# A change to a kernel

A Trainium2 kernel in raw Bass. Each change is traced through the code before it is run; then its result is given, and at the end why.

## The inputs

From the reference program:

~~~python
D_MODEL = 1024
BATCH = 1
SEQ = 256
DEPTH = 4
N_MIXERS = 3
N_SUBLAYERS = 3
N_MOD = 3
Q_BLOCK = 128
LN_EPS = 1e-5
RMS_EPS = 1e-6
DEEPNORM_ALPHA = (2.0 * DEPTH) ** 0.25
DEEPNORM_BETA = (8.0 * DEPTH) ** -0.25
FFN_HIDDEN = ((8 * D_MODEL // 3 + 255) // 256) * 256
FFN_RES_WEIGHT = 0.5
MLA_HEADS = D_MODEL // 128
MLA_Q_RANK = 3 * D_MODEL // 8
MLA_KV_RANK = D_MODEL // 4
MLA_NOPE_DIM = 128
MLA_ROPE_DIM = 64
MLA_V_DIM = 128
ROPE_THETA = 10000.0
DIFF_HEAD_DIM = 64
DIFF_HEADS = D_MODEL // (2 * DIFF_HEAD_DIM)
LAMBDA_STD = 0.1
SSM_INNER = 2 * D_MODEL
SSM_HEAD_DIM = 64
SSM_HEADS = SSM_INNER // SSM_HEAD_DIM
SSM_STATE = 128
SSM_GROUPS = 4
SSM_CONV = 4
SSM_CHUNK = 128
SSM_CONV_DIM = SSM_INNER + 2 * SSM_GROUPS * SSM_STATE
N_MLA_LAYERS = (DEPTH + 2) // 3
N_DIFF_LAYERS = (DEPTH + 1) // 3
N_SSM_LAYERS = DEPTH // 3
DEPTH_2 = 1
N_MEM = 256
GN_EPS = 1e-5
ATT_HEADS = 8
ATT_HEAD_DIM = 64
ATT_WIDTH = ATT_HEADS * ATT_HEAD_DIM
ROT_DIM = ATT_HEAD_DIM // 4
def setup_inputs(seed=0):
    out = dict(first_inputs(seed))
    for name, value in second_inputs(seed + 1).items():
        if name != "x":
            out[name + "_2"] = value
    return out
def setup_inputs(seed=0):
    import zlib
    import numpy as np
    out = dict(_drawn_inputs(seed))
    spreads = {}
    factors = {'mla_q_norm_g': 8.0,
     'mla_kv_norm_g': 8.0,
     'diff_lambda_q': 8.0,
     'diff_lambda_k': 8.0,
     'diff_subln_g': 8.0,
     'ssm_conv_b': 8.0,
     'ssm_d_skip': 8.0,
     'ssm_norm_g': 8.0,
     'ret_gn_g_2': 2.854}
    for name, (base, spread) in spreads.items():
        noise = np.random.default_rng([zlib.crc32(name.encode()), seed]).standard_normal(out[name].shape)
        drawn = base * np.exp(spread * noise) if base else spread * noise
        out[name] = __import__('jax').numpy.asarray(drawn.astype(out[name].dtype))
    for name, factor in factors.items():
        out[name] = (out[name] * factor).astype(out[name].dtype)
    return out
~~~

## The kernel

This version passes the check below. Parts that the changes do not touch are left out, as marked.

~~~python
import math
from contextlib import ExitStack
import numpy as np
import concourse.bass as bass
from concourse import mybir
F32 = mybir.dt.float32
F32R = mybir.dt.float32r
I32 = mybir.dt.int32
ACT = mybir.ActivationFunctionType
ALU = mybir.AluOpType
AX = mybir.AxisListType.X
ds = bass.ds
P = 128
D = 1024
DC = D // P
S = 256
ST = S // P
DEPTH = 4
SUB = 3
# ... lines 20 to 29 left out
MODU = 3 * D // 2
TWO_PI = 2 * math.pi
MLA_H, MLA_ROPE, QR, KVR = 8, 64, 384, 256
# ... lines 33 to 35 left out
def constants():
# ... lines 37 to 66 left out
    def tables(width, rot, theta):
        half = rot // 2
# ... lines 69 to 95 left out
        at, o = {}, 0
# ... lines 97 to 108 left out
def column(name, at=0):
# ... lines 110 to 136 left out
        self.kind, self.args = kind, args
        self.n = n
        self.lin = {}
# ... lines 140 to 142 left out
class Plan:
    def __init__(self, steps):
        self.steps, self.total = [], {}
        self.mods = SUB * DEPTH
# ... lines 147 to 150 left out
        self.lin = 0
# ... lines 152 to 174 left out
    def linear(self, st, name, loads, units=(1, 2), pairs=1):
# ... lines 176 to 180 left out
        st.lin[name] = g
# ... lines 182 to 207 left out
    def plan_xatt(self, st, w):
        self.cols(st, "q", w["q"], 0, D)
        self.cols(st, "k", w["kv"], 0, D)
        self.cols(st, "v", w["kv"], D, 2 * D)
# ... lines 212 to 215 left out
    def plan_mla(self, st, s, w):
        self.linear(st, "latent", [[("cols", w["in"], 0)], [("cols", w["in"], 256)],
                                   [("part", w["in"], 512, 0, 192), ("part", w["in"], 640, 192, 64)]])
        self.linear(st, "q", [[("q_up", w["q"], h, k) for k in range(3)] + [("q_up_rope", w["q"], h, k) for k in range(3)]
                              for h in range(0, MLA_H, 2)], (1, 1))
        self.linear(st, "kv", [[("rows2", w["kv"], h)] for h in range(0, MLA_H, 4)], (2, 2), pairs=2)
        self.project(st, w["out"], DC)
SEMS = sorted({k for v in SIGNALS.values() for k in v})
def walk(eng, g, turn, first=2, last=0):
    rounds = (g.n - first - last) // 4
    if rounds < 2:
        first, rounds = g.n, 0
    elif not last:
        first = g.n - 4 * rounds
    for i in range(first):
        turn(i, None)
    if rounds:
        with eng.Fori(0, rounds) as it:
            for i in range(first, first + 4):
                turn(i, it)
        for i in range(first + 4 * rounds, g.n):
            turn(i, None)
def program(nc, plan, A, out, first, second):
    steps = plan.steps
    NB = len(plan.blocks)
    ctx = ExitStack()
    with ctx:
        def sem(name):
            return ctx.enter_context(nc.semaphore(name))
# ... lines 245 to 247 left out
        def at(name, shape, offset, dt=F32):
            assert base <= offset and offset + 4 * int(np.prod(shape[1:])) <= base + 4 * 53200 - 64
            return nc.alloc_sbuf_tensor_at(name, shape, dt, offset=offset)
        def room(nbytes):
            o = top[0]
            top[0] += (nbytes + 31) // 32 * 32
            return o
        raw = [at(f"raw{i}", [P, SLOT], room(4 * SLOT)) for i in range(RAW)]
        whi = [at(f"whi{i}", [P, SLOT], room(4 * SLOT), F32R) for i in range(2)]
        wlo = [at(f"wlo{i}", [P, SLOT], room(4 * SLOT), F32R) for i in range(2)]
        o_ah, o_al, o_hh, o_hl = room(4 * FC * S), room(4 * FC * S), room(4 * DC * S), room(4 * DC * S)
        A_hi, A_lo = at("A_hi", [P, FC, S], o_ah, F32R), at("A_lo", [P, FC, S], o_al, F32R)
        H_hi, H_lo = at("H_hi", [P, DC, S], o_hh, F32R), at("H_lo", [P, DC, S], o_hl, F32R)
        ax = at("ax", [P, DC, S], room(4 * DC * S))
        o_z = room(4 * DC * S)
        z = at("z", [P, DC, S], o_z)
        o_hf = room(4 * DC * S)
        hf = at("hf", [P, DC, S], o_hf)
        o_s1 = room(4 * 16 * S)
        o_mod = room(4 * 2 * MODU)
        mod_w = at("mod_w", [P, 2, MODU], o_mod)
        crow = at("crow", [DC, P], room(4 * P))
        mod_first = [mod_w[:, 0, :], mod_w[:, 1, :]]
        mod_first += [at(f"mod_first{i}", [P, MODU], o)[:, :] for i, o in enumerate(
            (o_hh, o_hh + 4 * MODU, o_s1, o_s1 + 4 * MODU, o_ah + 4 * ST * D, o_ah + 4 * ST * D + 4 * MODU))]
        mod_acc = at("mod_acc", [P, 2, MODU], room(4 * 2 * MODU))
        K1 = at("K1", [P, first[2]], room(4 * first[2]))
        V = at("V", [P, VCOLS], room(4 * VCOLS))
        cond = at("cond", [P, DC], room(32))
        modc = at("modc", [P, 24], room(96))
        G1, B1, G2, B2, gw = (at(k, [P, DC], room(32)) for k in ("G1", "B1", "G2", "B2", "gw"))
        t8 = at("t8", [P, 2, DC], room(64))
        std = at("std", [P, 2, S], room(8 * S))
# ... lines 281 to 287 stand in the diff
        rows = at("rows", [P, 8, P], o_al)
        x_in = at("x_in", [P, ST, D], o_ah)
        x_out = at("x_out", [P, ST, D], o_s1)
        posi = at("posi", [P, S], o_al + 8192, I32)
# ... lines 292 to 302 left out
        stat = at("stat", [P, 4, 16], room(256))
# ... lines 304 to 318 left out
        dtb, alog = at("dtb", [P, SSM_H], room(128)), at("alog", [P, SSM_H], room(128))
        skiprow, dskip = at("skiprow", [P, SSM_H], room(128)), at("dskip", [P, 16], room(64))
# ... lines 321 to 323 left out
        assert 4 * second[2] + 4 * ST * D <= 8 * 2 * MODU
        assert top[0] <= base + 4 * 53200 - 64, top[0]
        ps = ctx.enter_context(nc.psum_tensor("ps", [P, 8, 512], F32))
        def kc(name, lo=0, hi=None):
            o, w = first[1][name]
            return K1[:, o + lo:o + (w if hi is None else hi)]
        def kc2(name, lo=0, hi=None):
            o, w = second[1][name]
            return K2[:, o + lo:o + (w if hi is None else hi)]
# ... lines 333 to 346 left out
        w_loaded = [sem(f"w_loaded{i}") for i in range(RAW)]
        w_hi, w_lo = sem("w_hi"), sem("w_lo")
        products = sem("products")
        banks_free = [sem("banks_free0"), sem("banks_free1")]
# ... lines 351 to 358 stand in the diff
            x = A[name]
            while len(x.shape) > 1:
                x = x.rearrange("a b -> (a b)") if len(x.shape) == 2 else x.rearrange("a b c -> a (b c)")
            return x.rearrange("(r p) -> r p", p=P)
        def init_loads():
# ... lines 364 to 371 left out
            for i in range(DEPTH):
# ... lines 373 to 383 left out
        def _(sp):
# ... lines 385 to 410 left out
            def load(b, it=None):
                if b >= RAW:
                    sp.wait_ge(w_lo, 2 * (b - RAW + 1) if it is None else 2 * (b - RAW + 1) + 8 * it)
                for kind, *a in plan.blocks[b]:
                    if kind == "cols":
                        w, c = a
                        a = [w, ds(c if it is None else it * 512 + c, 256)]
                    elif kind == "out":
                        w, j = a
                        a = [w, ds(2 * j if it is None else it * 8 + 2 * j, 2)]
                    sp.dma_start(*view(kind, b % RAW, *a)).then_inc(w_loaded[b % RAW], 16)
            def load_mod(sub, k, half, it=None):
                u = 16 * sub + 2 * k + half
                if u >= 2:
                    sp.wait_ge(mod_used, u - 1 if it is None else u - 1 + 2 * it)
                w = A["w_mod"][sub // SUB][:, sub % SUB * 3 * D + half * MODU:][:, 0:MODU]
                row = k * P if it is None else it * P + k * P
                sp.dma_start(mod_w[:, half, :], w[ds(row, P), :]).then_inc(mod_loaded[half], 16)
            for st in steps:
                if st.kind == "init":
# ... lines 431 to 433 left out
                    for u in range(2 * DC):
# ... lines 435 to 440 left out
                        if u >= ring:
                            sp.wait_ge(mod_used, u - ring + 1)
                        w = A["w_mod"][0][u // 2 * P:u // 2 * P + P, u % 2 * MODU:u % 2 * MODU + MODU]
                        sp.dma_start(mod_first[u % ring], w).then_inc(first_loaded[u % ring], 16)
                if st.kind == "ffn":
                    nxt = st.args[0] + 1
                    mods = nxt < min(SUB * DEPTH, plan.mods)
                    def turn_in(i, it):
                        if g.b + i >= 2:
                            load(g.b + i, it)
                        if mods and i >= 2 and i % 2:
                            load_mod(nxt, (i - 2) // 4, (i - 2) // 2 % 2, it)
                    g = st.lin["in"]
                    peeled = 6 if g.b < RAW else 2
                    walk(sp, g, turn_in, peeled)
                    def turn_out(i, it):
                        load(g.b + i, it)
                        if mods and i in (1, 3):
                            load_mod(nxt, 6, i // 2, it)
                    for half in range(2 * mods):
                        load_mod(nxt, 5, half)
                    g = st.lin["out"]
                    walk(sp, g, turn_out, 1, 2)
                    if st.args[0] == SUB * DEPTH - 1:
# ... lines 465 to 467 left out
                if st.kind in ("mla", "diff", "ssm", "hyb", "xatt"):
                    nxt = st.args[0] + 1 if st.kind not in ("hyb", "xatt") else 10 ** 6
                    todo = [(nxt, k, half) for k in range(DC) for half in range(2)] if nxt < plan.mods else []
# ... lines 471 to 478 stand in the diff
                if st.kind == "store":
                    sp.wait_ge(s["out_ready"], st.n["out_ready"] + 1)
                    sp.dma_start(out[0].rearrange("(t p) d -> p t d", p=P), x_out[:, :, :]).then_inc(stored, 16)
                    sp.wait_ge(stored, 16)
        @block.gpsimd
# ... lines 484 to 507 stand in the diff
            def link(ins):
                step[0] += 1
                ins.then_inc(act_step, 1)
                act.wait_ge(act_step, step[0])
            def copy(dst, src):
                return nc.scalar.activation(dst, src, ACT.Copy)
            def convert(b, it=None, upb=0):
                if b >= NB:
                    return
                act.wait_ge(w_loaded[b % RAW], plan.load_at[b] if it is None else plan.load_at[b] + 16 * it)
                for h in range(2):
                    if b >= 2:
                        u = plan.used[b - 2][h]
                        act.wait_ge(products, u if it is None else 4 * upb * it + u)
                    copy(whi[b % 2][:, h * HALF:(h + 1) * HALF], raw[b % RAW][:, h * HALF:(h + 1) * HALF]).then_inc(w_hi, 1)
# ... lines 523 to 532 left out
            def attend(n, heads, scale, kind):
                maps = 2 if kind == "diff" else 1
                full = kind == "xatt"
                width = 512 if full else CW
                tiles = ((0, S), (S, 2 * S)) if full else ((0, P), (P, CW))
                def exps(h):
                    act.wait_ge(s["maxed"], n["maxed"] + h + 1)
                    for m in range(maps):
                        for t, (a, b) in enumerate(tiles):
                            src = ps[:, 4 + h % 2, a:b] if full else prob[:, h % 4, m * width + a:m * width + b]
                            i = nc.scalar.activation(prob[:, h % 4, m * width + a:m * width + b], src, ACT.Exp,
                                                     bias=stat[:, h % 4, 4 + 2 * m + t:5 + 2 * m + t], scale=scale,
                                                     accum_out=None if kind == "dilated" else stat[:, h % 4, 8 + 2 * m + t:9 + 2 * m + t])
                    i.then_inc(s["exped"], 1)
                def turned(h):
                    act.wait_ge(s["turned"], n["turned"] + h + 1)
                    if h >= 2:
                        act.wait_ge(s["mixed"], n["mixed"] + h - 1)
                    copy(probT[:, h % 2, 0:width], ps[:, turned_bank(h), 0:width]).then_inc(s["turned_out"], 1)
                def rounded(h):
                    act.wait_ge(s["mixed"], n["mixed"] + h + 1)
                    if kind == "xatt":
                        copy(H_hi[:, 2 * h:2 * h + 2, :], ps[:, mixed_bank(h), :].rearrange("p (c n) -> p c n", c=2)).then_inc(s["mixed_hi"], 1)
                    else:
                        copy(H_hi[:, h, :], ps[:, mixed_bank(h), 0:S]).then_inc(s["mixed_hi"], 1)
                for i in range(heads + 4):
                    if i < heads:
                        exps(i)
                    if 2 <= i < heads + 2:
                        turned(i - 2)
                    if i >= 4 and kind in ("mla", "xatt"):
                        rounded(i - 4)
            def act_init(st, n):
                act.wait_ge(s["c_turned"], 1)
                nc.scalar.activation(cond[:, :], ps[:, 3, 0:DC], ACT.Silu).then_inc(s["cond_ready"], 1)
# ... lines 568 to 579 left out
                nc.scalar.activation(cosm[:, :], ang[:, 1, :], ACT.Sin, bias=kc("misc", 3, 4), scale=-1.0).then_inc(s["rope_sin"], 1)
                convert(0)
                convert(1)
                split_h(n)
            def act_ln(st, n):
# ... lines 585 to 590 left out
                nc.scalar.activation(std[:, 0, :], ps[:, 5, 0:S], ACT.Sqrt, bias=kc("misc", 1, 2), scale=1.0 / D).then_inc(s["std"], 1)
# ... lines 592 to 598 left out
            def act_ffn(st, n):
                g = st.lin["in"]
                def gate(i, it=None):
                    p = g.p + i
                    u = g.l + 2 * (i + 1)
                    act.wait_ge(products, u if it is None else 8 * it + u)
                    nc.scalar.activation(sg[:, i // 2 % 2], ps[:, bank(p):bank(p) + 2, 0:S], ACT.Silu)\
                        .then_inc(banks_free[p % 2], 1)
                def product_hi(j, it=None):
                    p = g.p + 2 * j + 1
                    v = plan.free_val[p]
                    act.wait_ge(banks_free[p % 2], v if it is None else 2 * it + v)
# ... lines 611 to 621 left out
            def projected(st):
                g = st.lin["out"]
                walk(act, g, lambda i, it: None if it is None and i == g.n - 1 else convert(g.b + i + 2, it, 2), 1, 2)
            def finish(g):
                convert(g.b + g.n + 1)
            def act_mla(st, n):
                g = st.lin["latent"]
                for j in range(3):
                    convert(g.b + j + 2)
                    evacuate(g, j, lat[:, 2 * j:2 * j + 2, :])
                    act.wait_ge(banks_free[(g.p + j) % 2], plan.free_val[g.p + j])
# ... lines 633 to 665 left out
            def fin_stats(n, i, scale, eps):
                act.wait_ge(s["fin_sum"], n["fin_sum"] + i + 1)
                nc.scalar.activation(z[:, 2 * i:2 * i + 2, :], ps[:, 4 + i, :].rearrange("p (c n) -> p c n", c=2), ACT.Sqrt,
                                     bias=kc("misc", eps, eps + 1), scale=scale).then_inc(s["fin_std"], 1)
# ... lines 670 to 685 left out
            def act_ssm(st, n):
                linear_evac(st.lin["z"], lambda j: Z[:, 2 * j:2 * j + 2, :], ACT.Silu)
                g = st.lin["xbc"]
                for j in range(g.n):
                    p = g.p + j
                    convert(g.b + j + 2)
                    act.wait_ge(banks_free[p % 2], plan.free_val[p])
# ... lines 693 to 722 left out
            def act_hyb(st, n):
# ... lines 724 to 729 left out
                attend(n, 8, 64.0 ** -0.5, "dilated")
# ... lines 731 to 739 left out
                projected(st)
            def act_mem(st, n):
# ... lines 742 to 745 left out
                nc.scalar.activation(tiny[:, 10:12], tiny[:, 8:10], ACT.Sqrt, bias=kc("misc", 2, 3), scale=1.0 / D).then_inc(s["mem_std"], 1)
            def act_xatt(st, n):
# ... lines 748 to 754 left out
                attend(n, XH, 256.0 ** -0.5, "xatt")
                projected(st)
            def act_pre(st, n):
# ... lines 758 to 763 left out
                nc.scalar.activation(std[:, 0, :], ps[:, 5, 0:S], ACT.Sqrt, bias=kc("misc", 2, 3), scale=1.0 / D).then_inc(s["std"], 1)
                split_h(n)
            def act_post(st, n):
# ... lines 767 to 775 left out
                nc.scalar.activation(std[:, 0, :], ps[:, 5, 0:S], ACT.Sqrt, bias=kc("misc", 2, 3), scale=1.0 / D).then_inc(s["std"], 1)
# ... lines 777 to 779 left out
            for st in steps:
                {"init": act_init, "ln": act_ln, "ln_last": act_ln, "ffn": act_ffn, "mla": act_mla, "diff": act_diff, "ssm": act_ssm,
# ... lines 782 to 784 left out
        def _(dve):
            step = [0]
            def link(ins):
                step[0] += 1
                ins.then_inc(dve_step, 1)
                dve.wait_ge(dve_step, step[0])
            tt, ts, stt = nc.vector.tensor_tensor, nc.vector.tensor_scalar, nc.vector.scalar_tensor_tensor
            def convert(b, it=None):
                if b >= NB:
                    return
                for h in range(2):
                    v = 2 * b + h + 1
# ... lines 797 to 802 stand in the diff
                    i, j = divmod(sub, SUB)
                    link(tt(modc[:, 0:16], ps[:, 6, 0:16], vcol(72 * i + 24 * j, 16), ALU.add))
                    link(ts(t8[:, 0, :], modc[:, 8:16], 1.0, None, ALU.add))
                    if sub:
                        g, b = vcol(LNG + 8 * (sub - 1), 8), vcol(LNB + 8 * (sub - 1), 8)
                        tt(G1[:, :], t8[:, 0, :], g, ALU.mult)
                        link(tt(t8[:, 1, :], t8[:, 0, :], b, ALU.mult))
                        tt(B1[:, :], t8[:, 1, :], modc[:, 0:8], ALU.add)
# ... lines 811 to 817 left out
                else:
                    nc.vector.tensor_copy(G2[:, :], vcol(LNG + 8 * (sub - 1), 8))
                    link(nc.vector.tensor_copy(B2[:, :], vcol(LNB + 8 * (sub - 1), 8)))
            def fold(n, ready):
                f = acc[:, 1:3, :]
                for q in range(1, 4):
                    dve.wait_ge(s[ready], n[ready] + q + 1)
                    link(tt(f, f if q > 1 else sq[:, 0:2, :], sq[:, 2 * q:2 * q + 2, :], ALU.add))
                tt(acc[:, 1, :], acc[:, 1, :], acc[:, 2, :], ALU.add).then_inc(s["folded"], 1)
            def gates(sub, n):
                dve.wait_ge(s["mod_sum"], n["mod_sum"] + 2)
                i, j = divmod(sub, SUB)
                link(tt(modc[:, 16:24], ps[:, 7, 0:8], vcol(72 * i + 24 * j + 16, 8), ALU.add))
                ts(gw[:, :], modc[:, 16:24], 1.0 if j == 1 else 0.5, None, ALU.mult)
            def residual():
                for c in range(DC):
                    i = ts(ax[:, c, :], z[:, c, :], G2[:, c:c + 1], B2[:, c:c + 1], ALU.mult, ALU.add)
                i.then_inc(s["ax_ready"], 1)
            def spread(n):
                for c in range(DC):
                    i = ts(hf[:, c, :], z[:, c, :], G1[:, c:c + 1], B1[:, c:c + 1], ALU.mult, ALU.add)
# ... lines 839 to 845 left out
            def dve_init(st, n):
                def modulation(u):
                    k, half = u // 2, u % 2
# ... lines 849 to 851 left out
                    if k == 0:
                        ts(mod_acc[:, half, :], w, cond[:, 0:1], None, ALU.mult).then_inc(mod_used, 1)
                        return
                    dve.wait_ge(mod_used, u - 1)
                    stt(mod_acc[:, half, :], w, cond[:, k:k + 1], mod_acc[:, half, :], ALU.mult, ALU.add).then_inc(mod_used, 1)
                dve.wait_ge(s["cond_ready"], 1)
# ... lines 858 to 863 left out
                link(ts(ang[:, 1, :], ang[:, 0, :], 1.0 / TWO_PI, magic, ALU.mult, ALU.add))
                link(ts(ang[:, 1, :], ang[:, 1, :], magic, None, ALU.subtract))
                c1, c2 = 6.28125, 0.0019350051879882812
                for c in (c1, c2, TWO_PI - c1 - c2):
                    link(stt(ang[:, 0, :], ang[:, 1, :], -c, ang[:, 0, :], ALU.mult, ALU.add))
# ... lines 869 to 874 left out
                nc.vector.tensor_reduce(tiny[:, 4:6], lamrow[:, 0:2, :], AX, ALU.add).then_inc(s["lam_sum"], 1)
# ... lines 876 to 882 left out
                convert(0)
                convert(1)
# ... lines 885 to 890 left out
            def dve_ln(st, n):
                sub = st.args[0]
                def running(c):
# ... lines 894 to 896 left out
                    tt(acc[:, 0, :], acc[:, 0, :] if c > 1 else z[:, 0, :], z[:, c, :], ALU.add).then_inc(s["zsum"], 1)
                g = steps[steps.index(st) - 1].lin["out"]
                for c in range(DC):
# ... lines 900 to 902 left out
                    stt(z[:, c, :], ybank(g, c), gw[:, c:c + 1], ax[:, c, :], ALU.mult, ALU.add).then_inc(s["z_ready"], 1)
# ... lines 904 to 909 left out
                for q in range(4):
                    r = slice(2 * q, 2 * q + 2)
                    stt(z[:, r, :], mean, -1.0 / D, z[:, r, :], ALU.mult, ALU.add).then_inc(s["centred"], 1)
                fold(n, "squared")
                if st.kind == "ln":
                    convert(g.b + g.n)
                coefficients(sub + 1, n)
# ... lines 917 to 920 left out
                if st.kind == "ln":
                    for q, lo in ((0, False), (1, False), (0, True), (2, False), (1, True), (3, False), (2, True), (3, True)):
                        if not lo:
                            for c in (2 * q, 2 * q + 1):
                                i = stt(hf[:, c, :], z[:, c, :], G1[:, c:c + 1], std[:, 1, :], ALU.mult, ALU.mult)
                            i.then_inc(s["hf"], 1)
                        else:
                            dve.wait_ge(s["h_hi"], n["h_hi"] + q + 1)
                            for c in (2 * q, 2 * q + 1):
                                i = stt(H_lo[:, c, :], hf[:, c, :], B1[:, c:c + 1], H_hi[:, c, :].bitcast(F32), ALU.add, ALU.subtract)
                            i.then_inc(s["h_lo"], 1)
                    convert(g.b + g.n + 1)
# ... lines 933 to 936 left out
                if st.kind == "ln":
                    gates(sub + 1, n)
                residual()
            def dve_ffn(st, n):
                g = st.lin["in"]
                def product(j, it=None):
                    p = g.p + 2 * j + 1
                    v = plan.free_val[p - 1]
                    dve.wait_ge(banks_free[(p - 1) % 2], v if it is None else 2 * it + v)
                    u = g.l + 4 * (j + 1)
                    dve.wait_ge(products, u if it is None else 8 * it + u)
                    tt(am[:, j % 2], sg[:, j % 2], ps[:, bank(p):bank(p) + 2, 0:S], ALU.mult).then_inc(banks_free[p % 2], 1)
                def product_lo(j, it=None):
                    v = n["a_hi"] + j + 1
                    dve.wait_ge(s["a_hi"], v if it is None else 2 * it + v)
# ... lines 952 to 969 stand in the diff
                tiles = ((0, S), (S, 2 * S)) if full else ((0, P), (P, CW))
                dve.wait_ge(s["ax_ready"], n["ax_ready"])
                def maxima(h):
                    b = h % 4
# ... lines 974 to 978 left out
                    else:
                        for m in range(maps):
                            src = ps[:, score_bank(h, m, maps), 0:CW]
                            mask = kc("causal") if kind != "dilated" else kc2("dil_add")
                            link(tt(prob[:, b, m * CW:(m + 1) * CW], src, mask, ALU.add))
# ... lines 984 to 987 left out
                    ts(stat[:, b, 4:4 + 2 * maps], stat[:, b, 0:2 * maps], -scale, None, ALU.mult).then_inc(s["maxed"], 1)
                def normal(h):
                    b = h % 4
                    dve.wait_ge(s["exped"], n["exped"] + h + 1)
                    if kind == "dilated":
                        for t, (x, y) in enumerate(tiles):
                            i = stt(prob[:, b, x:y], prob[:, b, x:y], 1.0, kc2("dil_times", x, y), ALU.mult, ALU.mult,
# ... lines 995 to 997 left out
                    if kind == "diff":
# ... lines 999 to 1001 left out
                    if kind == "diff":
                        link(i)
                        for t, (x, y) in enumerate(tiles):
                            i = stt(prob[:, b, x:y], prob[:, b, CW + x:CW + y], stat[:, b, 14 + t:15 + t], prob[:, b, x:y],
                                    ALU.mult, ALU.add)
                    i.then_inc(s["probs"], 1)
                def output(h):
                    if kind in ("mla", "xatt"):
# ... lines 1010 to 1018 left out
                    if kind == "diff":
# ... lines 1020 to 1023 left out
                for i in range(heads + 4):
                    if i < heads:
                        maxima(i)
                    if 1 <= i <= heads:
# ... lines 1028 to 1035 stand in the diff
                for c in range(5):
                    g = vcol(column("mla_q_norm_g", 3 * idx + c)) if c < 3 else vcol(column("mla_kv_norm_g", 2 * idx + c - 3))
                    i = stt(latn[:, c, :], lat[:, c, :], g, std[:, c // 3, :], ALU.mult, ALU.mult)
                    if c in (2, 4):
                        i.then_inc(s["lat_n"], 1)
                for i, (a, b) in enumerate(((0, 3), (3, 5))):
                    dve.wait_ge(s["lat_hi"], n["lat_hi"] + i + 1)
                    tt(A_lo[:, a:b, :], latn[:, a:b, :], A_hi[:, a:b, :].bitcast(F32), ALU.subtract).then_inc(s["lat_lo"], 1)
                dve.wait_ge(s["kr_rot"], n["kr_rot"] + 1)
# ... lines 1045 to 1052 stand in the diff
                for i in range(2):
                    dve.wait_ge(s["qr_rot"], n["qr_rot"] + i + 1)
                    if i:
                        dve.wait_ge(s["qr_ready"], n["qr_ready"] + i)
# ... lines 1057 to 1075 stand in the diff
                    r = slice(2 * i, 2 * i + 2)
                    link(nc.vector.reciprocal(z[:, r, :], z[:, r, :]))
                    stt(O1[:, r, :], O1[:, r, :], tiny[:, 1:2], z[:, r, :], ALU.mult, ALU.mult).then_inc(s["fin_n"], 1)
                    if i:
                        fin_low(n, i - 1)
# ... lines 1081 to 1087 stand in the diff
                    p = g.p + j
                    dve.wait_ge(products, g.l + (j + 1) * g.upb)
                    if j >= 2:
                        dve.wait_ge(s["conv_out"], n["conv_out"] + j - 1)
                    for d in range(4):
                        for c in range(2):
                            src, dst = ps[:, bank(p) + c, 0:S - d], conv[:, j % 2, c, d:S]
                            w = vcol(CONVW + 24 * (3 - d) + 2 * j + c)
                            if d == 0:
                                i = ts(dst, src, w, vcol(column("ssm_conv_b", 2 * j + c)), ALU.mult, ALU.add)
                            else:
                                i = stt(dst, src, w, dst, ALU.mult, ALU.add)
                            if d == 3 and c == 1:
                                i.then_inc(banks_free[p % 2], 1)
                            else:
                                step[0] += 1
                                i.then_inc(dve_step, 1)
                                if d or c:
                                    dve.wait_ge(dve_step, step[0] - 1)
                g = st.lin["dt"]
                convert(g.b + 2)
                dve.wait_ge(products, g.l + 1)
                dve.wait_ge(s["conv_out"], n["conv_out"] + 12)
                link(tt(dts[:, 0], ps[:, bank(g.p):bank(g.p) + 2, 0:SSM_H], dtb[:, :].unsqueeze(1).to_broadcast([P, 2, SSM_H]), ALU.add))
# ... lines 1112 to 1114 left out
                dve.wait_ge(banks_free[g.p % 2], plan.free_val[g.p])
                link(tt(dts[:, 5], dts[:, 4], dts[:, 3], ALU.add))
                stt(dts[:, 6], dts[:, 5], -1.0, alog[:, :].unsqueeze(1).to_broadcast([P, 2, SSM_H]), ALU.mult, ALU.mult).then_inc(s["adt"], 1)
# ... lines 1118 to 1130 left out
                def mixing(h):
# ... lines 1132 to 1134 left out
                    for t, (a, b) in enumerate(((0, S), (S, CW))):
                        i = stt(mixw[:, h % 2, a:b], dec[:, h % 2, a:b], dts[:, 5, t, h:h + 1], CB[:, h // 8, a:b], ALU.mult, ALU.mult)
                    i.then_inc(s["mixing"], 1)
                def output(c):
# ... lines 1139 to 1141 left out
                    link(stt(yt[:, c % 2, :], XC[:, c, :], dskip[:, c:c + 1], ps[:, 6 + c % 2, 0:S], ALU.mult, ALU.add))
# ... lines 1143 to 1150 left out
                for i in range(4):
                    dve.wait_ge(s["fin_std"], n["fin_std"] + i + 1)
                    link(nc.vector.reciprocal(std[:, i % 2, :], std[:, i % 2, :]))
                    for c in range(4 * i, 4 * i + 4):
                        k = stt(Z[:, c, :], Z[:, c, :], vcol(column("ssm_norm_g", c)), std[:, i % 2, :], ALU.mult, ALU.mult)
                    k.then_inc(s["fin_n"], 1)
# ... lines 1157 to 1163 stand in the diff
                dve.wait_ge(second_loaded, 32)
                for i in range(8):
                    X = (QN, KN)[i // 2 % 2]
                    r = slice(4 * (i // 4) + 2 * (i % 2), 4 * (i // 4) + 2 * (i % 2) + 2)
# ... lines 1168 to 1174 left out
                    tt(X[:, r, :], rtmp[:, 0], rtmp[:, 1], ALU.add).then_inc(s["rot_out"], 1)
                attend(n, 8, 64.0 ** -0.5, "dilated")
# ... lines 1177 to 1186 left out
                for i in range(2):
                    dve.wait_ge(s["fin_mean"], n["fin_mean"] + i + 1)
                    r = slice(4 + 2 * i, 6 + 2 * i)
                    stt(O1[:, r, :], ps[:, 4 + i, :].rearrange("p (c n) -> p c n", c=2), -1.0 / P, O1[:, r, :], ALU.mult, ALU.add)\
                        .then_inc(s["fin_cent"], 1)
                dve.wait_ge(s["fin_cent"], n["fin_cent"] + 2)
                for i in range(4):
                    dve.wait_ge(s["fin_std"], n["fin_std"] + i + 1)
                    link(nc.vector.reciprocal(z[:, 2 * i:2 * i + 2, :], z[:, 2 * i:2 * i + 2, :]))
                    for c in range(2 * i, 2 * i + 2):
                        gain = vcol(column("attn_gn_g_2", c)) if i < 2 else vcol(column("ret_gn_g_2", c - 4))
                        k = stt(O1[:, c, :], O1[:, c, :], gain, z[:, c, :], ALU.mult, ALU.mult)
# ... lines 1199 to 1206 left out
                projected(st)
# ... lines 1208 to 1214 left out
            def dve_xatt(st, n):
                for i in range(st.lin["q"].n):
                    convert(st.lin["q"].b + i + 2)
# ... lines 1218 to 1224 left out
                splits(st.lin["k"])
                splits(st.lin["v"])
                attend(n, XH, 256.0 ** -0.5, "xatt")
                projected(st)
            def dve_pre(st, n):
                g = steps[steps.index(st) - 2].lin["out"]
                fold(n, "squared")
                convert(g.b + g.n)
# ... lines 1233 to 1235 left out
                for c in range(DC):
                    i = stt(hf[:, c, :], ax[:, c, :], vcol(column(st.args[0], c)), std[:, 1, :], ALU.mult, ALU.mult)
# ... lines 1238 to 1244 left out
            def dve_post(st, n):
# ... lines 1246 to 1249 left out
                for q in range(4):
# ... lines 1251 to 1254 left out
                    tt(ax[:, r, :], ax[:, r, :], z[:, r, :], ALU.add).then_inc(s["ax_ready"], 1)
# ... lines 1256 to 1262 left out
        def _(pe):
# ... lines 1264 to 1271 left out
            def wait_banks(p, it=None):
                if plan.free_need[p] or it is not None:
                    v = plan.free_need[p]
                    pe.wait_ge(banks_free[p % 2], v if it is None else 2 * it + v)
            def wait_split(b, h, it=None):
                v = 2 * b + h + 1
                pe.wait_ge(w_lo, v if it is None else 8 * it + v)
# ... lines 1279 to 1294 left out
            def project(st, x_hi, x_lo, ready, count, per):
                g = st.lin["out"]
                def turn(i, it=None):
# ... lines 1298 to 1306 left out
                    for h, c in order:
                        k = 2 * i + h
                        if c == 0:
                            if h == 0 or per == 1:
                                v = count + k // per + 1
                                pe.wait_ge(ready, v if it is None else 4 * it + v)
# ... lines 1313 to 1329 left out
            def pe_init(st, n):
# ... lines 1331 to 1343 left out
                pe.wait_ge(mod_used, 16)
# ... lines 1345 to 1350 left out
            def pe_ln(st, n):
                more = st.args[0] + 1 < min(plan.mods, SUB * DEPTH)
                if more:
                    pe.wait_ge(mod_used, 16 * (st.args[0] + 2))
# ... lines 1355 to 1362 left out
            def pe_ffn(st, n):
                g = st.lin["in"]
                walk(pe, g, lambda i, it: columns(g, i, H_hi, H_lo, it, wait=(s["h_lo"], n["h_lo"] - 4) if i == 0 else None))
                project(st, A_hi, A_lo, s["a_lo"], n["a_lo"], 2)
            def attend(n, heads, kind):
# ... lines 1368 to 1420 left out
                pe.wait_ge(s["mixed_out"], n["mixed_out"] + heads - 1)
            def pe_mla(st, n):
# ... lines 1423 to 1463 left out
                for i in range(4):
                    p = st.lin["q"].p + i
                    pe.wait_ge(banks_free[p % 2], plan.free_val[p])
# ... lines 1467 to 1471 left out
                for i in range(4):
                    p = g.p + i
                    pe.wait_ge(banks_free[p % 2], plan.free_val[p])
                attend(n, MLA_H, "mla")
                project(st, H_hi, H_lo, s["mixed_out"], n["mixed_out"], 1)
            def read(g, pairs=1):
                for p in range(g.p, g.p + pairs * g.n)[-2:]:
                    pe.wait_ge(banks_free[p % 2], plan.free_val[p])
# ... lines 1480 to 1487 left out
            def pe_diff(st, n):
                row(st.lin["qk"], H_hi, H_lo, wait=(s["h_lo"], n["h_lo"] - 4))
# ... lines 1490 to 1638 left out
def schedule(A):
    def ffn(s):
        return ("ffn", s, A["ffn_w_in"][s // SUB, s % SUB // 2], A["ffn_w_out"][s // SUB, s % SUB // 2])
    todo = [("init",)]
# ... lines 1643 to 1658 left out
def kernel(**inputs):
# ... lines 1660 to 1663 left out
    for name in _INS:
        a = np.ascontiguousarray(inputs[name])
        arrays[f"in_{name}_dram"] = a
        A[name] = nc.dram_tensor(f"in_{name}_dram", a.shape, mybir.dt.from_np(a.dtype), kind="ExternalInput").ap()
    out = nc.dram_tensor("out_0_dram", (1, S, D), F32, kind="ExternalOutput").ap()
    (first, at1), (second, at2) = constants()
    plan = Plan(schedule(A))
    program(nc, plan, A, out, (nc.inline_tensor(first, name="constants_first").ap(), at1, first.shape[1]),
            (nc.inline_tensor(second, name="constants_second").ap(), at2, second.shape[1]))
    r = _run(nc, [arrays], core_ids=[0])
    return r.results[0]["out_0_dram"]
~~~

## The check

Each version is built for the chip and then run in the instruction-level simulator with its race detector on. The run must end, and the outputs must be finite and agree with the reference within bounds. A version can fail by a data race, a semaphore race, a deadlock, NaN or inf, wrong values, a read of memory that it has not written, or a refusal by the build. The simulator fills memory that was never written with NaN and refuses most reads of bytes that still belong to an earlier tile. The race detector takes semaphore waits and drains, with what follows from them, as order. Queue order serves between TensorE's matmuls and transposes, except in the row-tile case below; on another engine it does not order a compute instruction's write after an earlier compute instruction's read, whatever the distance. It also counts as data races, when nothing orders them, two engines on one PSUM bank and 32-partition quadrant, reads included; two matmuls from different row tiles of one tiling mode into one bank and quadrant; and two Pool instructions in which different Q7 cores both read or both write the same 16 partitions, the cores being counted from each operand's start partition. A wait on an engine's compute instruction covers its earlier compute instructions. Most reads of SBUF or PSUM bytes last written under another tensor's name are refused, padding included.

## Change 1, to the kernel above

~~~diff
--- before.py
+++ after.py
@@ -281,7 +281,6 @@
         cosm, sinm = at("cosm", [P, S], room(4 * S)), at("sinm", [P, S], room(4 * S))
         tiny = at("tiny", [P, 64], room(256))
         acc = at("acc", [P, 3, S], room(12 * S))
-        pool_tick = at("pool_tick", [P, 16], room(64))
         sq = at("sq", [P, DC, S], o_s1 + 4 * DC * S)
         sg = at("sg", [P, 2, 2, S], o_s1)
         am = at("am", [P, 2, 2, S], o_s1 + 16 * S)
@@ -351,8 +350,8 @@
         init_loaded, mod_loaded = sem("init_loaded"), [sem("mod_loaded0"), sem("mod_loaded1")]
         c_loaded, first_loaded = sem("c_loaded"), [sem(f"first_loaded{i}") for i in range(len(mod_first))]
         second_loaded = sem("second_loaded")
-        mod_used = sem("mod_used")
-        dve_step, act_step, pool_step = sem("dve_step"), sem("act_step"), sem("pool_step")
+        mod_used, mod_clear = sem("mod_used"), sem("mod_clear")
+        dve_step, act_step = sem("dve_step"), sem("act_step")
         stored = sem("stored")
         s = {k: sem(k) for k in SEMS}
         def rows_of(name):
@@ -471,8 +470,9 @@
                     for g in st.lin.values():
                         for b in range(g.b, g.b + g.n):
                             load(b)
-                            late = g is st.lin["out"] and b == g.b + 1
-                            while todo and (late or b < st.lin["out"].b):
+                            late = st.kind != "ssm" and g is st.lin["out"] and b == g.b + 1
+                            early = g is st.lin["z"] or g is st.lin["out"] if st.kind == "ssm" else b < st.lin["out"].b
+                            while todo and (late or early):
                                 load_mod(*todo.pop(0))
                                 if not late:
                                     break
@@ -484,24 +484,10 @@
         def _(pool):
             n = min(plan.mods, SUB * DEPTH)
             if n > 1:
-                pool.wait_ge(s["cond_ready"], 1)
-                with pool.Fori(1, n) as sub:
+                for sub in range(1, n):
                     pool.wait_ge(s["mod_sum"], sub * 2)
                     pool.wait_ge(s["ax_ready"], sub)
-                    for k in range(DC):
-                        for half in range(2):
-                            pool.wait_ge(mod_loaded[half], sub * 128 + 16 * (k + 1) - 128)
-                            nc.gpsimd.tensor_tensor(pool_tick[:, 2 * k + half:2 * k + half + 1], cond[:, 0:1], cond[:, 0:1], ALU.add)
-                            w = mod_w[:, half, :]
-                            if k == 0:
-                                nc.gpsimd.tensor_scalar(mod_acc[:, half, :], w, cond[:, 0:1], 1.0, ALU.mult, ALU.mult)\
-                                    .then_inc(mod_used, 1)
-                                continue
-                            nc.gpsimd.tensor_scalar(w, w, cond[:, k:k + 1], 1.0, ALU.mult, ALU.mult).then_inc(pool_step, 1)
-                            pool.wait_ge(pool_step, sub * 14 - 14 + 2 * (k - 1) + half + 1)
-                            pool.wait_ge(mod_used, sub * 16 + 2 * k + half - 1)
-                            nc.gpsimd.tensor_tensor(mod_acc[:, half, :], mod_acc[:, half, :], w, ALU.add)\
-                                .then_inc(mod_used, 1)
+                    nc.gpsimd.memset(mod_acc[:, :, :], 0.0).then_inc(mod_clear, 1)
         @block.scalar
         def _(act):
             step = [0]
@@ -797,6 +783,18 @@
                     dve.wait_ge(w_hi, v if it is None else 8 * it + v)
                     r = slice(h * HALF, (h + 1) * HALF)
                     tt(wlo[b % 2][:, r], raw[b % RAW][:, r], whi[b % 2][:, r].bitcast(F32), ALU.subtract).then_inc(w_lo, 1)
+            def modulate(sub, k, half, it=None):
+                u = 16 * sub + 2 * k + half
+                loaded = 128 * (sub - 1) + 16 * (k + 1)
+                dve.wait_ge(mod_loaded[half], loaded if it is None else loaded + 16 * it)
+                if k == 0:
+                    dve.wait_ge(mod_clear, sub)
+                dve.wait_ge(mod_used, u - 1 if it is None else u - 1 + 2 * it)
+                c = cond[:, k:k + 1] if it is None else cond[:, ds(it + k, 1)]
+                stt(mod_acc[:, half, :], mod_w[:, half, :], c, mod_acc[:, half, :], ALU.mult, ALU.add).then_inc(mod_used, 1)
+            def next_mods(st):
+                nxt = st.args[0] + 1
+                return [(nxt, k, half) for k in range(DC) for half in range(2)] if nxt < min(SUB * DEPTH, plan.mods) else []
             def coefficients(sub, n):
                 if sub < SUB * DEPTH:
                     dve.wait_ge(s["mod_sum"], n["mod_sum"] + 1)
@@ -952,18 +950,35 @@
                     r = slice(2 * j, 2 * j + 2) if it is None else ds(it * 4 + 2 * j, 2)
                     tt(A_lo[:, r, :], am[:, j % 2], A_hi[:, r, :].bitcast(F32), ALU.subtract).then_inc(s["a_lo"], 1)
                 def turn(i, it=None):
+                    if mods and i >= 2 and i % 2 == 0:
+                        modulate(mods, (i - 1) // 4, (i - 1) // 2 % 2, it)
                     convert(g.b + i + 2, it)
                     if i % 2 == 1:
                         product(i // 2, it)
                     if i % 2 == 0 and i >= 2:
                         product_lo(i // 2 - 1, it)
+                mods = st.args[0] + 1 if st.args[0] + 1 < min(SUB * DEPTH, plan.mods) else 0
                 walk(dve, g, turn)
                 product_lo(FP - 1)
-                projected(st)
-            def projected(st):
+                def turn_out(i, it):
+                    if mods and i == 0:
+                        modulate(mods, 5, 0)
+                        modulate(mods, 5, 1)
+                    if mods and i in (1, 3):
+                        modulate(mods, 6, i // 2, it)
+                    if it is not None or i < g.n - 2:
+                        convert(g.b + i + 2, it)
                 g = st.lin["out"]
-                walk(dve, g, lambda i, it: None if it is None and i >= g.n - 2 else convert(g.b + i + 2, it), 1, 2)
-            def attend(n, heads, scale, kind):
+                walk(dve, g, turn_out, 1, 2)
+            def projected(st, mods=()):
+                g = st.lin["out"]
+                assert g.n <= 8
+                for i in range(g.n):
+                    if i < g.n - 2:
+                        convert(g.b + i + 2)
+                    if mods:
+                        modulate(*mods.pop(0))
+            def attend(n, heads, scale, kind, mods=()):
                 maps = 2 if kind == "diff" else 1
                 full = kind == "xatt"
                 width = 512 if full else CW
@@ -1028,8 +1043,12 @@
                         normal(i - 1)
                     if i >= 4:
                         output(i - 4)
+                    if mods:
+                        modulate(*mods.pop(0))
+                assert not mods
             def dve_mla(st, n):
-                splits(st.lin["latent"])
+                mods = next_mods(st)
+                splits(st.lin["latent"], mods)
                 idx = st.args[0] // 9
                 dve.wait_ge(s["lat_std"], n["lat_std"] + 1)
                 link(nc.vector.reciprocal(std[:, :, :], std[:, :, :]))
@@ -1045,8 +1064,8 @@
                 tt(rtmp[:, 0, 0, :], lat[:, 5, :], cosm[:, :], ALU.mult)
                 link(tt(rtmp[:, 1, 0, :], ps[:, 5, 0:S], sinm[:, :], ALU.mult))
                 tt(KRp[:, :], rtmp[:, 0, 0, :], rtmp[:, 1, 0, :], ALU.add).then_inc(s["kr_ready"], 1)
-                splits(st.lin["q"])
-                splits(st.lin["kv"])
+                splits(st.lin["q"], mods)
+                splits(st.lin["kv"], mods)
                 cos2 = cosm[:, :].unsqueeze(1).to_broadcast([P, 2, S])
                 sin2 = sinm[:, :].unsqueeze(1).to_broadcast([P, 2, S])
                 dve.wait_ge(s["kr_ready"], n["kr_ready"] + 1)
@@ -1057,19 +1076,22 @@
                     tt(rtmp[:, 0], QRp[:, 2 * i:2 * i + 2, :], cos2, ALU.mult)
                     link(tt(rtmp[:, 1], ps[:, 4 + i, :].rearrange("p (c n) -> p c n", c=2), sin2, ALU.mult))
                     tt(QRp[:, 2 * i:2 * i + 2, :], rtmp[:, 0], rtmp[:, 1], ALU.add).then_inc(s["qr_ready"], 1)
-                attend(n, MLA_H, 192.0 ** -0.5, "mla")
+                attend(n, MLA_H, 192.0 ** -0.5, "mla", mods)
                 projected(st)
-            def splits(g):
+            def splits(g, mods=()):
                 for i in range(g.n):
                     convert(g.b + i + 2)
+                    if mods:
+                        modulate(*mods.pop(0))
             def fin_low(n, i):
                 dve.wait_ge(s["fin_hi"], n["fin_hi"] + i + 1)
                 r = slice(2 * i, 2 * i + 2)
                 tt(H_lo[:, r, :], O1[:, r, :], H_hi[:, r, :].bitcast(F32), ALU.subtract).then_inc(s["fin_lo"], 1)
             def dve_diff(st, n):
-                splits(st.lin["qk"])
-                splits(st.lin["v"])
-                attend(n, 8, 64.0 ** -0.5, "diff")
+                mods = next_mods(st)
+                splits(st.lin["qk"], mods)
+                splits(st.lin["v"], mods)
+                attend(n, 8, 64.0 ** -0.5, "diff", mods)
                 dve.wait_ge(s["mixed_out"], n["mixed_out"] + 8)
                 for i in range(4):
                     dve.wait_ge(s["fin_std"], n["fin_std"] + i + 1)
@@ -1081,7 +1103,8 @@
                 fin_low(n, 3)
                 projected(st)
             def dve_ssm(st, n):
-                splits(st.lin["z"])
+                mods = next_mods(st)
+                splits(st.lin["z"], mods)
                 g = st.lin["xbc"]
                 for j in range(g.n):
                     convert(g.b + j + 2)
@@ -1157,7 +1180,7 @@
                     dve.wait_ge(s["fin_hi"], n["fin_hi"] + i + 1)
                     r = slice(4 * i, 4 * i + 4)
                     tt(A_lo[:, r, :], Z[:, r, :], A_hi[:, r, :].bitcast(F32), ALU.subtract).then_inc(s["fin_lo"], 1)
-                projected(st)
+                projected(st, mods)
             def dve_hyb(st, n):
                 for g in list(st.lin.values())[:-1]:
                     splits(g)
~~~

### Trace

1. Hunks in order.
- Hunk 1 drops `pool_tick` (64 bytes of SBUF).
- Hunk 2 replaces `pool_step` with `mod_clear`.
- Hunk 3 (SP, mixers) changes when `load_mod` is issued: ssm uses `z` and `out`, the others are as before.
- Hunk 4 turns Pool's loop into Python and leaves one `memset` of `mod_acc` per sub, incrementing `mod_clear`.
- Hunk 5 adds `modulate` and `next_mods` on Vector: `mod_loaded`, `mod_clear`, `mod_used`, `mod_w`, `cond`, `mod_acc`.
- Hunk 6 puts `modulate` in the ffn turns, and gives `projected` and `attend` a `mods` list.
- The remaining hunks pass that list through mla, diff and ssm.

2. Names and space. Space shrinks by 64 bytes and the semaphore count is unchanged. `pool_tick` and `pool_step` occur in print only in removed lines. Pool's `cond_ready` wait goes together with its reads of `cond`. Vector still has `dve.wait_ge(s["cond_ready"], 1)` in init before every `modulate`.

3. The clear. Does the memset overtake a reader? Pool waits `mod_sum >= 2*sub`, both sums of the previous accumulation. PE made those after `mod_used` reached `16*sub` (init: `pe.wait_ge(mod_used, 16)`), so earlier Vector writes and PE reads both precede it. Vector's first product of a sub waits `mod_clear >= sub`. Pool's next memset again waits for PE's sums, which follow Vector's products. The order closes around the ring. Pool touches SBUF only, all 128 partitions, and no later Pool work is unordered with it.

4. Can the clear arrive too late for Vector? For sub t+1, wanted during step t, Pool needs `mod_sum` 2(t+1) and `ax_ready` t+1. The ln step before calls `gates`, which waits for the second `mod_sum`, and then `residual`. The old Pool code needed the same values before `pe_ln` could pass `mod_used >= 16*(t+2)`, a wait standing ahead of ln t's own residual. The increments thus exist before ln t. Their init source is in omitted lines, but for t >= 1 the latest is the preceding ln's residual, already behind Vector.

5. In-place accumulation. Take sub 1, k 1, half 0: u = 18. Vector waits `mod_used >= 17`, so u = 16, the previous writer of this half, is complete. For k 0, half 0 the wait is 15, plus the clear. The Trainium skill, on VectorE, warns that its pipeline drain does not make a same-engine read after a write safe; here a semaphore wait stands between them.
SP's overwrite of `mod_w[half]` for u likewise waits `u - 1`, after the reader u-2. `mod_loaded` value: sub 1, k 0 gives 16; sub 2, k 0 gives 144 after eight loads of 16. Only one load per half is in flight, so no other DMA can fill the count. `mod_used` now has a single incrementing engine.

6. ffn `in`, 22 blocks (hidden 2816). `walk` on Vector: five rounds, first = 2, body i = 2..5. At i = 2 the call is k (1//4) = 0, half 0; at i = 4, k 0, half 1. With `it` 0..4 the index `it + k` covers columns 0..4, the load wait grows by 16 and the use wait by 2, matching. SP's peeled 2 or 6 both yield k 0..4 at odd turns.
Does Vector wait on a load that SP cannot issue? Vector turn i consumes what SP issues at turn i+1, after `load(g.b+i+1)`, which needs `w_lo` through block i+1-RAW; Vector has already split through i+1. SP's own `mod_used` wait is for a product four turns earlier. No cycle.

7. The seam into `out`. SP issues k 5 before `out` block 0; its second load waits for u index 9, consumed on Vector at turn 20. In that turn `modulate` precedes `convert(g.b + 22)`, which needs that very `out` block. Had the order been reversed there would be a cycle; as written it closes.
`out` has 11 blocks: turn 0, then two rounds of i = 1..4, then 9 and 10. Turn 0 does k 5 twice; i = 1, 3 do half 0, 1 of k 6 + it = 6, 7. That makes 16. The convert condition skips only turns 9 and 10, as the old lambda did. Loop check: `convert(out+6)` in turn 4 needs SP past load index 14, which waits for index 12, used in turn 1.

8. mla. SP: 3 + 4 + 2 = 9 early loads, then 7 at `out.b + 1`. Vector: 9 in the splits and 7 in the 12 turns of `attend`, so `assert not mods` holds.
Split i: `convert(b+i+2)` needs SP past load i+1, which wants product i-1, already issued. For the late loads SP must first pass `load(out.b+1)`; the `kv` splits already convert through that block, so it has been loaded. SP then alternates with Vector's attend products, and the later `out` blocks are first needed in `projected`, after attend.

9. diff: the splits of `qk` and `v` follow the SP order, with the remainder in attend's 12 turns. The exact planning lines are left out; the calls pair one for one with blocks before `out`.

10. ssm: `z` is 2048/256 = 8 blocks and `out` is 2048 rows, 8 blocks, eight products in each. Nothing is loaded during `xbc` and `dt`. SP at `out.b+2` issues the block and then waits for index 8, consumed in projected turn 0 after `convert(out.b+2)`. That convert needs only that block's load, issued before the wait. `g.n <= 8` holds, and the old walk unrolled eight turns too, so the converts are the same.

11. Legality. `scalar_tensor_tensor` has a [P,1] fp32 pointer scalar and two SBUF inputs, all starting at partition 0, so the skill's hang between Vector instructions with inputs in different quadrants does not apply. In the loop the scalar is `cond[:, ds(it + k, 1)]`, a register offset on a pointer scalar. Dynamic slices already serve tensor operands here, such as `ds(it * 4 + 2 * j, 2)`; the Trainium skill does not say whether a scalar pointer may be so addressed. The index stays within 0..7. This leaves some risk of refusal.

12. Reuse of the modulation space by the second block's constants: its load waits at lines 465–467 are left out. The last `modulate` is for sub 11, consumed by the ln before the first block's final ffn, and `mod_used` and `mod_sum` keep their meaning.

13. Values: zero plus eight products is the same sum as before, in the same k order.

14. Weighing. No fault follows from the printed lines. The riskiest new access is Vector's in-place update of `mod_acc` after Pool's clear, closed by `dve.wait_ge(mod_clear, sub)` and the `mod_used` wait of u-1. The dynamic pointer scalar is the main remainder. The forecast is a pass.

Verdict before the run: it passes the check (chance of passing: 82 in 100).

### Result

The version passed the check. It also gave the right result on a Trainium2 chip.

## Why change 1 passed

A near version deadlocked:

~~~text
DeadlockException: Deadlock detected!
simulate(): machine quiescent with 6 timeline(s) still parked — deadlock:
  Core 0: DVE waits for ACT, ACT waits for SP, SP waits for DVE.
  The program has branches, so an instruction said to be still to come may never run.
  Core 0: DVE is stuck at I-5114 (TensorTensor, kernel.py:785): w_hi (Sem104) is 44 and must be >= 45. ACT I-2003 (Activation, kernel.py:499) adds 1 on each pass of its loop, and ACT is stuck in that loop at I-2035; 435 more instructions would add to it.
[cut]
~~~

From that version to this one:

~~~diff
--- before.py
+++ after.py
@@ -951,6 +951,6 @@
                     tt(A_lo[:, r, :], am[:, j % 2], A_hi[:, r, :].bitcast(F32), ALU.subtract).then_inc(s["a_lo"], 1)
                 def turn(i, it=None):
-                    if mods and i >= 2 and i % 2:
-                        modulate(mods, (i - 2) // 4, (i - 2) // 2 % 2, it)
+                    if mods and i >= 2 and i % 2 == 0:
+                        modulate(mods, (i - 1) // 4, (i - 1) // 2 % 2, it)
                     convert(g.b + i + 2, it)
                     if i % 2 == 1:
~~~

The tightest place is the first ffn, between `in` and `out`. SP issues both k 5 loads (`for half in range(2 * mods)`) before `out` block 0. The second has u = 27 and waits `mod_used >= 26`, so product index 25 (k 4, half 1) must be done.

This version runs that product on Vector at turn 20 (i = 4, `it` = 4), ahead of `convert(g.b + i + 2, it)`, which takes block 22, the first `out` block. The line that keeps it right is `if mods and i >= 2 and i % 2 == 0:` placed before the convert.

The near version used odd turns, so index 25 fell in turn 21, after turn 20's convert of block 22. Its message fits: `w_hi` is 44 and must reach 45, and `v = 2 * b + h + 1` gives 45 for b = 22, h = 0. Vector waits for Scalar to round block 22, Scalar for SP to load it, and SP for Vector. The printed part of the message does not name SP's semaphore. The code leaves `mod_used`: with blocks 0 to 21 split, `w_lo` already meets what `load` asks for block 22, and only `load_mod` calls stand before it.

The deciding rule comes from the code: each engine stops in order at its waits, so a product that frees SP must precede the convert that needs SP's next block. The same order would bind on the chip. The near version was not run there.

The trace in hindsight. The forecast was right. Step 7 decided it: it traced the wait of the second k 5 load to product index 9 of the sub, put that product at Vector turn 20 and saw that it precedes `convert(g.b + 22)`. The near run shows the cycle that follows when it does not. Step 11's doubt about a scalar taken as `cond[:, ds(it + k, 1)]` is settled: it built and gave the right result on the chip. Step 9's block count, step 12's reuse of the space and PE's own reads of the sums in step 3 rested on left-out lines; the pass shows no failure from them.

To carry over. When work that frees a prefetch slot moves onto an engine that also consumes the prefetched stream, run the seam between two loops by hand: each freeing operation must stand before the first wait whose data the loader issues only after that slot is free.
